# A change to a kernel

A Trainium2 kernel in raw Bass. Each change is traced through the code before it is run; then its result is given, and at the end why.

## The inputs

From the reference program:

~~~python
D_MODEL = 1024
BATCH = 1
SEQ = 512
DEPTH = 1
DEC_BATCH = 8
DEC_SEQ = 4
PAST_LEN = 1024
PAGE_SIZE = 128
NSA_HEADS = 16
NSA_GROUPS = 4
NSA_HPG = NSA_HEADS // NSA_GROUPS
NSA_DK = D_MODEL // NSA_HEADS
CMP_BLOCK = 32
CMP_STRIDE = 16
CMP_HID = 4 * NSA_DK
SEL_BLOCK = 64
N_SEL = 16
WINDOW = 512
FORCE_BONUS = 1e4
N_KV_SLOTS = 4
DIFF_HEADS = 8
DIFF_DD = D_MODEL // (2 * DIFF_HEADS)
DIFF_DV = 2 * DIFF_DD
D_FF = 4 * D_MODEL
NUM_BUCKETS = 32
MAX_DISTANCE = 128
Q_BLOCK = 128
EPS = 1e-6
NEG_INF = -1e30
TINY = 1e-30
SPLIT_SIZES = (NSA_HEADS * NSA_DK, 6 * NSA_GROUPS * NSA_DK, 3 * NSA_HEADS,
               2 * DIFF_HEADS * DIFF_DD, 2 * DIFF_HEADS * DIFF_DD, DIFF_HEADS * DIFF_DV,
               D_MODEL, D_MODEL)
SPLIT_POINTS = tuple(int(v) for v in np.cumsum(SPLIT_SIZES)[:-1])
N_IN = int(sum(SPLIT_SIZES))
kernel_name = "nsa_diffattn_gated_hybrid_step"
~~~

The reference program's inputs, by name, type and shape:

~~~text
x_prompt: float32 [1, 512, 1024]
x_sample: float32 [8, 4, 1024]
cache_nsa_kv: float32 [1, 80, 128, 4, 4, 64]
cache_diff_kv: float32 [1, 80, 128, 2, 8, 128]
cache_nsa_win: float32 [1, 8, 512, 2, 4, 64]
page_table: int32 [8, 8]
rel_bias_table: float32 [32, 24]
attn_norm: float32 [1, 1024]
w_in: float32 [1, 1024, 7728]
nsa_q_gain: float32 [1, 64]
nsa_k_gain: float32 [1, 64]
cmp_pe_k: float32 [1, 32, 64]
cmp_w1_k: float32 [1, 2048, 256]
cmp_w2_k: float32 [1, 256, 64]
cmp_pe_v: float32 [1, 32, 64]
cmp_w1_v: float32 [1, 2048, 256]
cmp_w2_v: float32 [1, 256, 64]
diff_q_gain: float32 [1, 64]
diff_k_gain: float32 [1, 64]
lambda_q1: float32 [1, 64]
lambda_k1: float32 [1, 64]
lambda_q2: float32 [1, 64]
lambda_k2: float32 [1, 64]
diff_subln: float32 [1, 128]
w_o: float32 [1, 1024, 1024]
mlp_norm: float32 [1, 1024]
w_up: float32 [1, 1024, 4096]
w_down: float32 [1, 4096, 1024]
~~~

## The kernel

This version passes the check below. Parts that the changes do not touch are left out, as marked.

~~~python
import math
from contextlib import ExitStack
import numpy as np
import concourse.bass as bass
from concourse import mybir
from concourse.alu_op_type import AluOpType as ALU
F32 = mybir.dt.float32
F32R = mybir.dt.float32r
I32 = mybir.dt.int32
ACT = mybir.ActivationFunctionType
AX = mybir.AxisListType
P = 128
D_MODEL = 1024
SEQ = 512
DEC_B, DEC_T = 8, 4
N_DEC = DEC_B * DEC_T
# ... lines 17 to 20 left out
HEADS, GROUPS, DK = 16, 4, 64
HPG = HEADS // GROUPS
KVW = GROUPS * DK
CMP_BLOCK, CMP_STRIDE, CMP_HID = 32, 16, 256
SEL_BLOCK = 64
N_SLC = -(-(PAST + DEC_T) // SEL_BLOCK)
WINDOW = 512
DHEADS, DD, DV = 8, 64, 128
# ... lines 29 to 36 left out
QT = SEQ // P
TT = QT + 1
CW = 512
# ... lines 40 to 44 left out
    def __init__(self, eng, sem, base=0):
        self.eng, self.sem, self.base, self.n = eng, sem, base, 0
# ... lines 47 to 50 left out
class Space:
# ... lines 52 to 54 left out
    def sb(self, name, shape, dt=F32):
        return self.ctx.enter_context(self.nc.sbuf_tensor(f"{self.stage}_{name}", shape, dt))
    def ctx_sb(self, ctx, name, shape, dt=F32):
        return ctx.enter_context(self.nc.sbuf_tensor(f"{self.stage}_{name}", shape, dt))
    def ps(self, name, shape):
        return self.ctx.enter_context(self.nc.psum_tensor(f"{self.stage}_{name}", shape, F32))
    def sem(self, name):
        self.sems.append(self.nc.alloc_semaphore(f"{self.stage}_{name}"))
        return self.sems[-1]
# ... lines 64 to 66 left out
class Shared:
    def __init__(self, nc, ctx):
# ... lines 69 to 81 left out
        self.win_in = [s.sem(f"win_in{k}") for k in range(WINDOW // P)]
# ... lines 83 to 97 left out
    def early(self, ctx):
# ... lines 99 to 103 left out
        self.win = s.ctx_sb(ctx, "win", [P, 2, WINDOW // P, 2 * KVW])
# ... lines 105 to 107 left out
        self.kc = s.ctx_sb(ctx, "kc", [P, KVW])
# ... lines 109 to 116 left out
def constant_loads(sp, d, g):
# ... lines 118 to 120 left out
    for b in range(2):
        rows = slice(ROWS * b, ROWS * (b + 1))
        sp.dma_start(a.b_nsa[rows, :], d["decb"][0:HEADS].rearrange("h t k -> (h t) k")).then_inc(g.consts_in, 16)
        sp.dma_start(a.b_win[rows, :], d["decb"][0:HEADS, :, PAST - WINDOW:NCOL].rearrange("h t k -> (h t) k")
# ... lines 125 to 131 left out
def pair_rows(sp, d, g, i):
    tok = slice(2 * DEC_T * i + SEQ, 2 * DEC_T * (i + 1) + SEQ)
    sp.dma_start(g.ahead.qn, d["q"][tok, :]).then_inc(g.q_in, 16)
    sp.dma_start(g.ahead.qd, d["qd"][tok, :]).then_inc(g.q_in, 16)
    sp.dma_start(g.ahead.kc[:], d["kc_s"][P * i:P * (i + 1), :]).then_inc(g.kc_in, 16)
def page_values(sp, d, g, i):
    return [[sp.value_load(g.table[0:1, (2 * i + b) * N_PAGES + k:(2 * i + b) * N_PAGES + k + 1],
                           min_val=0, max_val=d["cache_nsa"].shape[0] - 1) for k in range(N_PAGES)] for b in range(2)]
def sel_load(sp, d, g, pages, ks):
    sel = g.big[:].rearrange("p b (k e) -> p b k e", k=N_PAGES)
    for k in ks:
# ... lines 143 to 152 stand in the diff
        sp.dma_start(g.ahead.dk[n][:, b, :], d["cache_diff"][bass.ds(pages[b][k], 1), :, 0:1024]
                     .rearrange("n p e -> (n p) e")).then_inc(g.dk_in[n], 16)
def prompt_rows(g):
    return g.big[:, 1, :].rearrange("p (t c) -> p t c", t=QT)
def closing_loads(sp, d, g):
    sp.dma_start(g.big[:, 0, :].rearrange("p (k c) -> p k c", k=KT),
# ... lines 159 to 161 left out
def page_rows(nc, g, d, dst, pair, block, s, arrived):
    rows = d["cache_nsa"].rearrange("n t (h e) -> (n t h) e", h=2)
    nc.gpsimd.indirect_dma_start(dst[:, 4 * block + s, :], None, rows,
                                 bass.IndirectOffsetOnAxis(ap=g.row_ids[:, 4 * pair + block, s:s + 1], axis=0)
                                 ).then_inc(arrived, 16)
def turned_blocks(dst):
    return dst.rearrange("p h g (b r) -> p b g h r", r=32)
def spread(ap, n):
    return bass.AP(tensor=ap.tensor, offset=ap.offset, ap=[[0, n]] + [list(x) for x in ap.ap][-1:])
# ... lines 171 to 181 left out
NC = len(CHUNKS)
# ... lines 183 to 186 left out
    return bass.AP(tensor=t.tensor, offset=t.offset, ap=[[BROW, HEADS + DHEADS], [1, BROW]])
def bias_strips(d, first, n):
    t = d["kc_s"]
    return bass.AP(tensor=t.tensor, offset=t.offset + first * BROW + BTOP - 384, ap=[[BROW, n], [-1, P], [1, STRIP]])
def project(nc, d, shared):
    with ExitStack() as ctx:
# ... lines 193 to 200 left out
        ssum = s.sb("ssum", [P, TT])
# ... lines 202 to 265 left out
        def _(sp):
# ... lines 267 to 289 left out
            for n, (c, t) in enumerate(units):
# ... lines 291 to 317 left out
                for dst, src in dests(c, t):
                    sp.dma_start(dst, src).then_inc(stored[n % 3], 16)
# ... lines 320 to 324 left out
        def _(act):
# ... lines 326 to 330 left out
            def square(t):
# ... lines 332 to 334 left out
                nc.scalar.activation(squares[:], x[:, t, :], ACT.Square, accum_out=ssum[:, t:t + 1]).then_inc(x_sq, 1)
# ... lines 336 to 351 left out
            nc.scalar.activation(rstd[:], ssum[:], ACT.Sqrt).then_inc(x_sq, 1)
# ... lines 353 to 362 left out
            for n, (c, t) in enumerate(units):
                kind = CHUNKS[c][1] if c < NC else "gate"
                cols = 48 if c == NC else (CW if t < QT else P)
# ... lines 366 to 374 left out
                if kind in ("query", "key", "key_value"):
# ... lines 376 to 381 left out
                    nc.scalar.activation(stat[0:a, n_sq % 2, 1, 0:b // DK], stat[0:a, n_sq % 2, 0, 0:b // DK],
                                         ACT.Sqrt).then_inc(rooted, 1)
# ... lines 384 to 393 left out
        def _(pool):
# ... lines 395 to 408 left out
            pages = shared.first[:].rearrange("p (q e) -> p q e", q=CMP_STRIDE)
# ... lines 410 to 414 left out
        def _(dve):
# ... lines 416 to 419 left out
            nc.vector.memset(ssum[:], 1.0).then_inc(ssum_set, 1)
# ... lines 421 to 442 left out
            nc.vector.tensor_scalar(ssum[:], ssum[:], 1.0 / D_MODEL, EPS, ALU.mult, ALU.add).then_inc(x_rstd, 1)
# ... lines 444 to 459 left out
            for n, (c, t) in enumerate(units):
                kind = CHUNKS[c][1] if c < NC else "gate"
                cols = CW if t < QT else P
# ... lines 463 to 619 left out
def compress(nc, d, shared):
    with ExitStack() as ctx:
# ... lines 622 to 645 left out
        turned, x_hi, x_lo = s.sem("turned"), s.sem("x_hi"), s.sem("x_lo")
# ... lines 647 to 665 left out
        def _(sp):
            def store(n):
# ... lines 668 to 671 left out
                else:
                    sp.dma_start(d["kc_p" if n % 2 == 0 else "vc_p"], out[0:CHP, n % 2, :]).then_inc(stored[n % 2], 16)
# ... lines 674 to 679 left out
            for a in range(4):
                sp.dma_start(raw[0][32 * a:32 * a + CHP, 0:4, :], nsa_p_tokens[a, :, :, 0:2 * KVW]).then_inc(prompt_in, 16)
# ... lines 682 to 703 left out
        def _(act):
# ... lines 705 to 721 left out
            def norm(n):
# ... lines 723 to 726 left out
                nc.scalar.activation(sq[0:r, :], pc[0:r, 0, 0:KVW], ACT.Square).then_inc(squared, 1)
                act.wait_ge(summed, n + 2)
                nc.scalar.activation(stat[0:r, 1, :], stat[0:r, 0, :], ACT.Sqrt).then_inc(rooted, 1)
# ... lines 730 to 749 left out
        def _(dve):
# ... lines 751 to 769 left out
            def lay_out(v):
# ... lines 771 to 777 left out
                src = raw[pair % 2].rearrange("p (b s) e -> p b s e", b=4)
                for s2 in range(2):
                    nc.vector.transpose(turned_blocks(laid[v % 2][:, 2 * s2:2 * s2 + 2, :, :]),
                                        src[:, :, 2 * jh + s2, KVW * k:KVW * (k + 1)]).then_inc(laid_out, 1)
            def lay_prompt(k):
# ... lines 783 to 786 left out
                nc.vector.transpose(laid_p[k].rearrange("p (s h) (g r) -> p s g h r", h=2, r=CHP),
                                    raw[0][:, 0:4, KVW * k:KVW * (k + 1)]).then_inc(laid_out, 1)
# ... lines 789 to 801 left out
            def rows(n):
# ... lines 803 to 806 left out
                if k:
                    nc.vector.tensor_copy(out[0:r, 1, :], pc[0:r, 1, 0:KVW]).then_inc(out_ready, 1)
# ... lines 809 to 839 left out
            for k in range(2):
                dve.wait_ge(turned, k + 1)
# ... lines 842 to 847 left out
        def _(pe):
# ... lines 849 to 879 left out
            for v in range(HALVES):
# ... lines 881 to 890 left out
                for j in range(4):
                    jp = 4 * jh + j
                    for ht in range(2):
# ... lines 894 to 907 left out
                        slot = 2 * j + ht
# ... lines 909 to 928 left out
            def hidden_turned(k):
# ... lines 930 to 932 left out
                ins.then_inc(turned, 1)
# ... lines 934 to 940 left out
HEADS_AT_ONCE = 4
# ... lines 942 to 950 left out
def load_head(sp, d, g, h, u):
    tok = lambda ap: ap.rearrange("(t p) c -> p t c", p=P)
    cols = lambda slot: bass.ds(h * P + slot * 1024, P)
    dq, dk, dv, dstrip = head_places(g)
    for dst, src in ((dq[:, u, :, :], tok(d["qd"][0:SEQ, cols(0)])), (dk[:, u, :, :], tok(d["diff_p"][:, cols(0)])),
                     (dv[:, u, :, :], tok(d["diff_p"][:, cols(1)])),
                     (dstrip[:, u, :], d["toep"][bass.ds(h + HEADS, 1), :, 0:SEQ].rearrange("h p x -> (h p) x"))):
        sp.dma_start(dst, src).then_inc(g.h_in[u], 16)
# ... lines 959 to 963 left out
def prompt_attention(nc, d, shared):
    with ExitStack() as ctx:
        s = Space(nc, ctx, "pa")
        q = s.sb("q", [P, 2, QT, HPG * DK])
        ks = s.sb("ks", [P, 2, QT, 2, DK])
        kw = s.sb("kw", [P, 2, QT, 2, DK])
# ... lines 970 to 985 stand in the diff
        q_t = s.sb("q_t", [P, 2, SEQ])
        keys = s.sb("keys", [P, 4, SEQ])
        kc_t = s.sb("kc_t", [P, 2, CHP])
        sc = s.sb("sc", [P, 6, 2, SEQ])
        p_t = s.sb("p_t", [P, 2, 2, SEQ])
        nmax = s.sb("nmax", [P, 6, 2])
# ... lines 992 to 994 left out
        cmp_max = s.sb("cmp_max", [P, QT * HPG])
        cmp_coef = s.sb("cmp_coef", [P, QT * HPG])
        mix = s.sb("mix", [P, 8, 3])
        part = s.sb("part", [P, 2, 2, DK])
        oa = s.sb("oa", [P, 2, QT, HPG * DK])
        ob = s.sb("ob", [P, QT, DHEADS, DV])
        ssum = s.sb("ssum", [P, QT * DHEADS])
        merge = s.sb("merge", [P, 2, QT, HPG * DK])
        osq = merge[:, 0, :, :].rearrange("p t (h e) -> p (t h) e", e=DV)
        ident = shared.ident
        lam, lv, gain = shared.ahead.lam, shared.lv, shared.gain
        ps_s = s.ps("ps_s", [P, 4, CW])
        ps_t = s.ps("ps_t", [P, 2, CW])
# ... lines 1008 to 1013 stand in the diff
        wide_done, wide_copied = s.sem("wide_done"), s.sem("wide_copied")
        blocks_zeroed, cmp_ready, cmp_probs = s.sem("blocks_zeroed"), s.sem("cmp_ready"), s.sem("cmp_probs")
        copied = {"act": s.sem("copied_act"), "dve": s.sem("copied_dve")}
        combined, step_sem, lam_dot, lam_exp = s.sem("combined"), s.sem("dve_step"), s.sem("lam_dot"), s.sem("lam_exp")
        oa_out = [s.sem(f"oa_out{u}") for u in range(2)]
        pool_step = s.sem("pool_step")
        o_sq, o_root, ob_scale = s.sem("o_sq"), s.sem("o_root"), s.sem("ob_scale")
        merge_in, merged = s.sem("merge_in"), s.sem("merged")
# ... lines 1022 to 1028 stand in the diff
            def __init__(self, n):
                h, t = divmod(n, QT)
                self.n, self.h, self.t, self.u, self.width, self.tile = n, h, t, h % HEADS_AT_ONCE, P * (t + 1), n
                self.opens_tile, self.closes_tile = True, True
                self.needs = [("q", h, 0), ("k", h, 0)] if t == 0 else []
                self.lhs = [q_t[x, h % 2, P * t:P * (t + 1)] for x in HALF]
                self.rhs = [keys[x, h % 2, 0:self.width] for x in HALF]
                self.bias = [dstrip[:, self.u, P * (QT - 1 - t):SEQ]] * 2
# ... lines 1037 to 1043 left out
        def q_place(g, hp):
            return q_t[:, hp, :] if g % 2 else q_more[:, hp, :]
        class Branch:
            def __init__(self, n):
# ... lines 1048 to 1054 left out
                if r == 0:
                    self.needs += [("k", DHEADS + g, 0), ("k", DHEADS + g, 1)]
                first, at = P * (QT - 1 - t), 2 * (1 - g % 2)
                v = (vs, vw)[br]
# ... lines 1059 to 1062 left out
                self.bias = [strip[:, self.u, 2 * hp + x, first:SEQ] for x in range(2)]
# ... lines 1064 to 1067 left out
                self.wide = ps_o[:, self.tile % 2, 0:2 * P].rearrange("p (h c) -> p h c", h=2)
                self.wide_part = self.wide[HALF[br], :, :]
        UNITS = [Head(n) if n < NH else Branch(n) for n in range(N)]
        LAG = 4
        FILL = {}
        for h in range(1, DHEADS):
# ... lines 1074 to 1085 stand in the diff
            for n in (j - LAG, j - LAG + 1):
                if 0 <= n < N:
                    TURN_ORDER += UNITS[n].turns
# ... lines 1089 to 1095 stand in the diff
        VALUES_AFTER = {n: [n - 2] for n in range(2, NH)}
        VALUES_AFTER[NH - 1] = [NH - 3, NH - 2]
        VALUES_AFTER[NH] = [NH - 1]
        assert sorted(sum(VALUES_AFTER.values(), [])) == list(range(NH))
        def free_level(x):
            return (wide_done, x.m) if x.m else (valued, NH)
        def place_of(x):
            kind, h, half = x
            if kind == "q":
                return q_t[:, h % 2, :] if h < DHEADS else q_place(h - DHEADS, half)
            if kind == "cp":
                return cmp_t
            if kind == "k":
                return keys[:, h % 2 if h < DHEADS else 2 * (1 - (h - DHEADS) % 2) + half, :]
            return kc_t[:, (h - DHEADS) % 2, :]
        @block.sync
        def _(sp):
            def tok(ap):
# ... lines 1114 to 1137 stand in the diff
            constant_loads(sp, d, shared)
            pair_rows(sp, d, shared, 0)
            shared.pages = [page_values(sp, d, shared, i) for i in range(2)]
            sp.wait_ge(combined, NH)
            sel_load(sp, d, shared, shared.pages[0], range(N_PAGES))
            for k in range(KEYS_AHEAD):
                key_load(sp, d, shared, shared.pages[0], 0, k)
            sp.wait_ge(o_sq, 1)
# ... lines 1146 to 1153 stand in the diff
                    sp.dma_start(tok(d["oa"][0:SEQ, at:at + P]), oa[:, g % 2, :, P * hp:P * (hp + 1)]).then_inc(oa_out[g % 2], 16)
                if g + 1 < GROUPS:
                    load_merge(g + 1)
            for u in range(2):
                sp.wait_ge(oa_out[u], 32 * (GROUPS // 2))
        @block.gpsimd
        def _(pool):
            pool.wait_ge(combined, NH)
            step = Chain(pool, pool_step)
            for t in range(QT):
                for h in range(0, DHEADS, 2):
# ... lines 1165 to 1170 left out
                step(nc.gpsimd.tensor_scalar(ssum[:, DHEADS * t:DHEADS * (t + 1)], osq[:, :, 0], 1.0 / DV, EPS, ALU.mult, ALU.add))
                for h in range(0, DHEADS, 2):
                    step(nc.gpsimd.tensor_tensor(ob[:, t, h:h + 2, :], ob[:, t, h:h + 2, :],
                                                 gain[:].unsqueeze(1).to_broadcast([P, 2, DV]), ALU.mult))
            nc.gpsimd.nop().then_inc(o_sq, 1)
            pool.wait_ge(ob_scale, 1)
            for g in range(GROUPS):
# ... lines 1178 to 1185 left out
                for hp in range(2):
                    for t in range(QT):
                        mine = oa[:, g % 2, t, P * hp:P * (hp + 1)]
                        pool.wait_ge(combined, NH + 2 * QT * g + QT * hp + t + 1)
# ... lines 1190 to 1192 left out
        def _(pe):
            def stand():
                pe.sem_inc(begun_pe, 1)
            def place(x):
                r = TURN[x]
                if r >= 2:
                    pe.wait_ge(copied[copier[r - 2]], copies[r - 2])
                return ps_t[:, r % 2, :]
            def of(entry):
                return copied[copier[TURN[entry]]], copies[TURN[entry]]
            def compressed(x):
# ... lines 1204 to 1209 stand in the diff
                    stand()
                    pe.wait_ge(*of(("c", h, 0)))
                elif kind == "cp":
                    pe.wait_ge(cmp_probs, g + 1)
                else:
                    pe.wait_ge(*of(("cp", h, 0)))
                stand()
                bank = place(x)
                if kind == "cs":
# ... lines 1219 to 1225 left out
                elif kind == "cp":
                    for r in range(QT):
                        ins = pe.transpose(bank[:, P * r:P * (r + 1)], cmp_p[:, P * r:P * (r + 1)], ident[:])
# ... lines 1229 to 1232 left out
                ins.then_inc(turned, 1)
            def fill(x):
# ... lines 1235 to 1238 left out
                if h < DHEADS:
                    if kind == "q":
                        pe.wait_ge(h_in[h % HEADS_AT_ONCE], 16 * H_LOADS * (h // HEADS_AT_ONCE + 1))
                        stand()
                    src = [(dq if kind == "q" else dk)[:, h % HEADS_AT_ONCE, t, :] for t in range(QT)]
                else:
                    g, u = h - DHEADS, (h - DHEADS) % 2
                    if kind == "q" and half == 0:
                        pe.wait_ge(g_in[u], 16 * G_LOADS * (g // 2 + 1))
                        stand()
                    if kind == "q":
                        src = [q[:, u, t, P * half:P * (half + 1)] for t in range(QT)]
                    elif kind == "k":
                        src = [(ks, kw)[half][:, u, t, :, :].rearrange("p a e -> p (a e)") for t in range(QT)]
                    else:
                        src = [kc[:, u, :, :].rearrange("p a e -> p (a e)")]
# ... lines 1255 to 1258 left out
                ins.then_inc(turned, 1)
            def scores(x):
                for need in x.needs:
                    pe.wait_ge(copied[copier[TURN[need]]], copies[TURN[need]])
# ... lines 1263 to 1268 left out
            def turn(x):
                for a, entry in enumerate(x.turns):
# ... lines 1271 to 1279 left out
                    ins.then_inc(turned, 1)
# ... lines 1281 to 1298 left out
            def values(x):
# ... lines 1300 to 1302 left out
                for a, entry in enumerate(x.turns):
                    pe.wait_ge(copied[copier[TURN[entry]]], copies[TURN[entry]])
# ... lines 1305 to 1326 left out
        def _(act):
            def exps(x):
                for a in range(2):
                    act.wait_ge(scored, 2 * x.n + a + 1)
                    tile = sc[:, x.n % 6, a, 0:x.width]
                    nc.scalar.activation(tile, tile, ACT.Exp, scale=-1.0, bias=nmax[:, x.n % 6, a:a + 1],
                                         accum_out=x.sums[a]).then_inc(probs, 1)
            def fill_copy(x):
                r = TURN[x]
                act.wait_ge(turned, r + 1)
                if x[0] == "cp" and x[1] > DHEADS:
                    act.wait_ge(turned, TURN["co", x[1] - 1, 1] + 1)
                out = place_of(x)
                nc.scalar.activation(out, ps_t[:, r % 2, 0:out.shape[1]], ACT.Copy).then_inc(copied["act"], 1)
            def wide_copy(x):
                act.wait_ge(wide_done, x.m + 1)
                if x.m:
                    act.wait_ge(valued, NH + x.m)
                nc.scalar.activation(o_t[:], x.wide, ACT.Copy).then_inc(wide_copied, 1)
            def copy(x):
                r = TURN[x.turns[0]]
                act.wait_ge(turned, r + 1)
                if x.n >= NH:
                    act.wait_ge(*free_level(x))
                elif x.free_level > 0:
                    act.wait_ge(valued, x.free_level)
                rows, w = x.values[0].shape[0], P * len(x.values)
# ... lines 1354 to 1385 stand in the diff
                dve.wait_ge(turned, r + 1)
                if g and half == 0:
                    dve.wait_ge(turned, TURN["cp", h - 1, 0] + 1)
                base = strip[:, g % 2, half, CMP_BLOCK - 1:CMP_BLOCK]
                bias = bass.AP(tensor=base.tensor, offset=base.offset,
                               ap=[list(base.ap[0]), [P, QT], [2 * STRIP, 2], [CMP_STRIDE, CHP]])
                dve.sem_inc(begun, 1)
# ... lines 1393 to 1401 stand in the diff
                nc.vector.tensor_tensor(rows, rows, cmp_max[:].unsqueeze(2).to_broadcast([P, QT * HPG, CHP]),
                                        ALU.subtract).then_inc(cmp_ready, 1)
            def cmp_sums(g):
                dve.wait_ge(cmp_probs, g + 1)
                step(nc.vector.tensor_reduce(cmp_coef[:], cmp_p.rearrange("p (n c) -> p n c", c=CHP), AX.X, ALU.add))
                step(nc.vector.tensor_scalar(cmp_coef[:], cmp_coef[:], TINY, None, ALU.max))
                step(nc.vector.reciprocal(cmp_coef[:], cmp_coef[:]))
                for r in range(QT):
                    mine = cmp_coef[:, HPG * r:HPG * (r + 1)]
                    step(nc.vector.tensor_tensor(mine, mine, gates[:, g % 2, QT - 1 - r, 0:3 * HPG:3], ALU.mult))
            def cmp_outputs(x):
                kind, h, half = x
                g, r = h - DHEADS, TURN[x]
                dve.wait_ge(turned, r + 1)
                dve.wait_ge(combined, NH + 2 * QT * g)
                dve.sem_inc(begun, 1)
                pair = slice(2 * half, 2 * half + 2)
                nc.vector.tensor_tensor(cmp_o[:, pair, :, :], ps_t[:, r % 2, :].rearrange("p (t h e) -> p t h e", t=2, h=HPG),
                                        cmp_coef[:, 2 * HPG * half:2 * HPG * (half + 1)].rearrange("p (t h) -> p t h", t=2)
                                        .unsqueeze(3).to_broadcast([P, 2, HPG, DK]), ALU.mult).then_inc(copied["dve"], 1)
# ... lines 1422 to 1427 left out
            def score(x):
                dve.wait_ge(scores_mm, x.n + 1)
                if x.n >= 6:
                    dve.wait_ge(turned, TURN[UNITS[x.n - 6].turns[-1]] + 1)
# ... lines 1432 to 1436 left out
            def fill_copy(x):
                r = TURN[x]
                dve.wait_ge(turned, r + 1)
                out = place_of(x)
                nc.vector.tensor_copy(out, ps_t[:, r % 2, 0:out.shape[1]]).then_inc(copied["dve"], 1)
            def copy(x):
                r = TURN[x.turns[1]]
                dve.wait_ge(turned, r + 1)
                dve.wait_ge(*free_level(x))
                rows, w = x.values[0].shape[0], P * len(x.values)
                nc.vector.tensor_copy(x.p_t[1][0:rows, 0:w], ps_t[0:rows, r % 2, 0:w]).then_inc(copied["dve"], 1)
# ... lines 1448 to 1459 left out
            def combine_head(x):
                dve.wait_ge(valued, x.n + 1)
                nc.vector.tensor_scalar(ob[:, x.t, x.h, :], x.out[0], mix[:, x.n % 8, 0:1], None, ALU.mult).then_inc(combined, 1)
            def scale_branches(x):
                dve.wait_ge(probs, 2 * x.n + 2)
                out = coef[:, x.m % 4, :].rearrange("p (h b) -> p h b", h=2)
                mine = gates[:, x.u, x.t, 6 * x.hp:6 * x.hp + 6].rearrange("p (h b) -> p h b", h=2)[:, :, 1:3]
                step(nc.vector.tensor_scalar(out, rsum[:, x.m % 8, :, 0:2], TINY, None, ALU.max))
                step(nc.vector.reciprocal(out, out))
                step(nc.vector.tensor_tensor(out, out, mine, ALU.mult))
            def combine_branches(x):
                dve.wait_ge(valued, NH + x.m + 1)
# ... lines 1472 to 1479 left out
                nc.vector.tensor_tensor(oa[:, x.u, x.t, P * x.hp:P * (x.hp + 1)].rearrange("p (h e) -> p h e", h=2),
                                        part[:, :, 0, :], cmp_o[:, QT - 1 - x.t, 2 * x.hp:2 * x.hp + 2, :],
                                        ALU.add).then_inc(combined, 1)
            fill_copy(("k", 0, 0))
            for j in range(0, N + LAG + 2, 2):
                for n in (j - 8, j - 7):
                    if 0 <= n < NH - 2:
                        combine_head(UNITS[n])
                if j < N:
                    score(UNITS[j])
                if 0 <= j - 2 < NH:
                    mix_maps(j - 2)
                for x in FILL.get(j, []):
                    if x[0] == "cs":
                        cmp_scores(x)
                    elif x[0] == "co":
# ... lines 1496 to 1520 stand in the diff
PAIRS = DEC_B // 2
ROWS = P // 2
NCOL = PAST + DEC_T
CMPS = ROWS
C_GROUP, C_STACK, C_IDX, C_WIN, C_MAP, C_NSA, C_DIFF = 0, 128, 192, 209, 213, 215, 343
C_ALL = 855
def decode_constants():
    c = np.zeros((P, C_ALL + 8), np.float32)
    for r in range(P):
        b, x = divmod(r, ROWS)
        h, t = divmod(x, DEC_T)
        for y in range(ROWS):
            c[r, C_GROUP + ROWS * b + y] = float(x // (HPG * DEC_T) == y // (HPG * DEC_T) and y % DEC_T == t)
# ... lines 1534 to 1541 left out
        half, dh = (r // 32) % 2, (r % 32) // DEC_T
# ... lines 1543 to 1548 left out
    shared = np.clip(np.minimum(c0 + CMP_BLOCK, s0 + SEL_BLOCK) - np.maximum(c0, s0), 0, None)
# ... lines 1550 to 1568 left out
def decode_attention(nc, d, shared):
    with ExitStack() as ctx:
        s = Space(nc, ctx, "de")
        sel = shared.big[:].rearrange("p b (k e) -> p b k e", k=N_PAGES)
        ahead = shared.ahead
        win, dk, qn, qd, kc = ahead.win, ahead.dk, ahead.qn, ahead.qd, ahead.kc
# ... lines 1575 to 1586 left out
        slot = s.sb("slot", [P, 4, CW])
# ... lines 1588 to 1610 left out
        q_in, kc_in, sel_in, win_in, dk_in, consts_in = (
# ... lines 1612 to 1615 left out
        turned, few_mm, few_read, scores_mm, scored = (
            s.sem(n) for n in ("turned", "few_mm", "few_read", "scores_mm", "scored"))
        copied = {"act": s.sem("copied_act"), "dve": s.sem("copied_dve")}
# ... lines 1619 to 1621 left out
        o_sq, o_root, nsa_out, diff_out = s.sem("o_sq"), s.sem("o_root"), s.sem("nsa_out"), s.sem("diff_out")
# ... lines 1623 to 1626 left out
        STEPS = decode_steps()
        N = len(STEPS)
        AT = {x: g for g, x in enumerate(STEPS)}
        SEL0, SEL1, WIN0, DIF0, DIF1 = range(5)
        NG = 5
        LAST = [("sel", 3, 0), ("sel", 7, 0), ("win", 3, 0), ("dif", 3, 3), ("dif", 7, 3)]
        GROUP_OF = {}
        for x, (kind, a, b) in enumerate((("sel", 0, 4), ("sel", 4, 8), ("win", 0, 4), ("dif", 0, 4), ("dif", 4, 8))):
# ... lines 1635 to 1638 left out
        pairs = range(PAIRS)
# ... lines 1640 to 1642 left out
        FEW_A = {AT[i, "win_n", 0, 0] + 3: i for i in pairs}
        FEW_B = {AT[i, "dif_n", 0, 3] + 3: i for i in pairs}
        after = lambda table, n: {g + n: i for g, i in table.items()}
        EXP_CMP, GROUP_AT, PG_STEP, SHARE_AT, IMP_STEP = (after(FEW_A, n) for n in (1, 3, 5, 6, 8))
# ... lines 1647 to 1686 left out
        def _(sp):
            def load_new(i):
                new = slice(2 * DEC_T * i, 2 * DEC_T * (i + 1))
                split = lambda ap: ap.rearrange("(b t) e -> t b e", b=2)
                sp.dma_start(sel_n, split(d["nsa_s"][new, 2 * KVW:4 * KVW])).then_inc(new_in, 16)
# ... lines 1692 to 1694 left out
            def load_new_v(i):
                sp.dma_start(vc[:], d["vc_s"][P * i:P * (i + 1), :]).then_inc(new_v_in, 16)
                with nc.allow_non_contiguous_dma("three gates of a head"):
                    for b in range(2):
                        at = 2 * DEC_T * i + SEQ + DEC_T * b
# ... lines 1700 to 1706 left out
            def load_v(pages, i, k):
                if i:
                    sp.wait_ge(dv_read, N_PAGES * (i - 1) + k + 1)
                for b in range(2):
                    sp.dma_start(dv[:, b, k, :], d["cache_diff"][bass.ds(pages[b][k], 1), :, 1024:2048]
                                 .rearrange("n p e -> (n p) e")).then_inc(dv_in[k], 16)
            def load_k(pages, i, k):
                n = N_PAGES * i + k - KEY_PAGES
                if n >= 0:
# ... lines 1716 to 1722 stand in the diff
            for i in range(PAIRS - 1):
                if i:
                    shared.pages.append(page_values(sp, d, shared, i + 1))
                pages, following = shared.pages[i:i + 2]
                sp.wait_ge(q_turned, i + 1)
                sp.wait_ge(turned, AT[i, "cmp", 0, 0] + 1)
                pair_rows(sp, d, shared, i + 1)
                for k in range(6):
                    load_v(pages, i, k)
                load_k(pages, i, 4)
                load_v(pages, i, 6)
                load_k(pages, i, 5)
                load_v(pages, i, 7)
# ... lines 1736 to 1739 left out
                load_k(pages, i, 6)
# ... lines 1741 to 1747 left out
            i, pages = PAIRS - 1, shared.pages[PAIRS - 1]
# ... lines 1749 to 1778 left out
        def _(pe):
            def stand():
                pe.sem_inc(begun_pe, 1)
            def turn(g):
                i, kind, k, m = STEPS[g]
                bank = ps_t[:, g % 4, :]
                if kind in ("sel", "win"):
                    src, arrived = (sel, sel_in) if kind == "sel" else (win, win_in)
# ... lines 1787 to 1791 left out
                elif kind in ("sel_n", "win_n", "dif_n"):
                    src = {"sel_n": sel_n, "win_n": win_n, "dif_n": dk_n}[kind]
# ... lines 1794 to 1814 left out
                elif kind == "p_sel" or kind == "p_win":
# ... lines 1816 to 1818 left out
                    for x in range(4):
                        cols = slice(P * (4 * k + x), P * (4 * k + x + 1))
# ... lines 1821 to 1834 left out
                ins.then_inc(turned, 1)
            def multiply(g):
                i, kind, k, m = STEPS[g]
                tile = slot[:, g % 4, :]
                pe.wait_ge(copied[owner[g]], level[g])
# ... lines 1840 to 1957 left out
        def _(act):
# ... lines 1959 to 1962 left out
            for g in range(TAIL):
                if g < N and owner[g] == "act":
                    act.wait_ge(turned, g + 1)
                    for rows, cols in pieces(g):
                        ins = nc.scalar.activation(slot[rows, g % 4, cols], ps_t[rows, g % 4, cols], ACT.Copy)
                    ins.then_inc(copied["act"], 1)
# ... lines 1969 to 1976 left out
                if g in ROOT_AT:
                    act.wait_ge(o_sq, 2 * ROOT_AT[g] + 2)
                    nc.scalar.activation(rr[:, 7:8], rr[:, 6:7], ACT.Sqrt).then_inc(o_root, 1)
# ... lines 1980 to 1982 left out
        def _(dve):
            step = Chain(dve, step_sem)
            def stand():
                dve.sem_inc(begun, 1)
# ... lines 1987 to 1997 left out
            def read(i, x):
# ... lines 1999 to 2001 left out
                if x in (SEL0, SEL1):
                    cols = slice(CW * x, CW * (x + 1))
                    nc.vector.tensor_tensor(s_sel[:, cols], bank, b_nsa[:, cols], ALU.add).then_inc(scored, 1)
# ... lines 2005 to 2008 left out
                else:
                    k = x - DIF0
                    cols = slice(CW * k, CW * (k + 1))
# ... lines 2012 to 2057 left out
            for g in range(TAIL):
                if g < N and owner[g] == "dve":
                    dve.wait_ge(turned, g + 1)
                    for rows, cols in pieces(g):
                        ins = nc.vector.tensor_copy(slot[rows, g % 4, cols], ps_t[rows, g % 4, cols])
                    ins.then_inc(copied["dve"], 1)
# ... lines 2064 to 2079 left out
                if g in CHOOSE_AT:
                    i = CHOOSE_AT[g]
                    dve.wait_ge(imp_mm, i + 1)
                    dve.wait_ge(scored, NG * i + SEL1 + 1)
# ... lines 2084 to 2120 left out
                if g in DIFF_AT:
# ... lines 2122 to 2129 left out
                    nc.vector.tensor_reduce(rr[:, 6:7], part[:, 0:DV], AX.X, ALU.add).then_inc(o_sq, 1)
                    dve.wait_ge(o_sq, 2 * i + 1)
                    nc.vector.tensor_scalar(rr[:, 6:7], rr[:, 6:7], 1.0 / DV, EPS, ALU.mult, ALU.add).then_inc(o_sq, 1)
                if g in DIFF_END:
                    i = DIFF_END[g]
                    dve.wait_ge(o_root, i + 1)
# ... lines 2136 to 2141 left out
PAIR = TOKENS // 2
def finish(nc, d, shared):
    with ExitStack() as ctx:
# ... lines 2145 to 2159 left out
        more = [w[N_DEC * k:N_DEC * (k + 1), 1, :].rearrange("p (j c) -> p j c", j=4) for k in range(2)]
# ... lines 2161 to 2166 left out
        ssum = s.sb("ssum", [P, TT])
# ... lines 2168 to 2176 left out
        merged, normed_out, turned, t_hi, t_lo = (s.sem(n) for n in ("merged", "normed", "turned", "t_hi", "t_lo"))
# ... lines 2178 to 2196 left out
        TURNS = [(what, t, k) for what, t in (("o", 0), ("o", 1), ("o", 2), ("o", 3), ("h", 0), ("o", 4), ("h", 1), ("h", 2),
                                              ("h", 3), ("h", 4)) for k in range(2)]
        TURN = {x: r for r, x in enumerate(TURNS)}
# ... lines 2200 to 2209 left out
        Y_PARTS = (slice(0, CW), slice(CW, D_MODEL - P))
        Y_LAST = slice(D_MODEL - P, D_MODEL)
        @block.sync
        def _(sp):
            def load(n):
                if n >= 2:
                    sp.wait_ge(w_split, n - 1)
                src, k = piece(n)
                sp.dma_start(w[:, n % 2, :].rearrange("p (k c) -> p k c", k=k), src).then_inc(w_in[n % 2], 16)
            def load_rows(t):
                src = d["x_prompt"][P * t:P * (t + 1), :] if t < QT else d["x_sample"]
                sp.dma_start(h[0:rows(t), t, :], src).then_inc(h_in[t], 16)
# ... lines 2222 to 2229 left out
            for k in range(2):
                for j, name in enumerate(("ga", "oa", "gb", "ob")):
                    sp.dma_start(more[k][:, j, :], d[name][SEQ:TOKENS, CW * k:CW * (k + 1)]).then_inc(sample_in[k], 16)
            load(0)
            sp.wait_ge(turned, TURN["o", QT, 1] + 1)
            for n in range(1, N_ALL):
                load(n)
            for part, cols in enumerate(Y_PARTS):
                for t in range(TT):
                    sp.wait_ge(y_ready, TT * part + t + 1)
                    dst = d["y_prompt"][P * t:P * (t + 1), cols] if t < QT else d["y_sample"][:, cols]
                    sp.dma_start(dst, h[0:rows(t), t, cols]).then_inc(y_out, 16)
# ... lines 2242 to 2247 left out
        def _(pool):
# ... lines 2249 to 2252 left out
            for b in range(DEC_B):
                pool.wait_ge(w_hi, 3 + 3 * b)
                pool.dma_start(d["win_s"][b, 0:WINDOW - DEC_T, :], d["cache_win"][b, DEC_T:WINDOW, :]).then_inc(window_kept, 16)
            pool.wait_ge(window_kept, 16 * DEC_B)
        @block.scalar
        def _(act):
# ... lines 2259 to 2269 left out
            def high_parts(what, t):
                for k in range(2):
                    r = TURN[what, t, k]
                    act.wait_ge(turned, r + 1)
# ... lines 2274 to 2276 left out
            def root(t):
# ... lines 2278 to 2280 left out
                nc.scalar.activation(squares[0:rows(t), :], h[0:rows(t), t, :], ACT.Square,
                                     accum_out=ssum[0:rows(t), t:t + 1]).then_inc(h_sq, 1)
# ... lines 2283 to 2324 left out
        def _(dve):
# ... lines 2326 to 2349 left out
            def norm(t, k):
                v = 2 * t + k
                if v >= 2:
                    dve.wait_ge(turned, TURN["h", (v - 2) // 2, k] + 1)
                if v == 0:
                    dve.wait_ge(turned, TURN["o", 1, 1] + 1)
# ... lines 2356 to 2418 left out
            def add_rows(part):
                cols = Y_PARTS[part]
                for t in range(TT):
# ... lines 2422 to 2424 left out
                    nc.vector.tensor_tensor(hv, ps[0:rows(t), q % 4, 0:cols.stop - cols.start], hv, ALU.add).then_inc(y_ready, 1)
# ... lines 2426 to 2471 left out
        def _(pe):
            def turn(what, t):
                n = rows(t)
                for k in range(2):
                    r = TURN[what, t, k]
                    if what == "h":
                        pe.wait_ge(normed_out, 2 * t + k + 1)
                        src = normed[k][0:n, :]
                    elif t < QT:
                        pe.wait_ge(o_in[t], 16)
                        src = o_rows[:, t, CW * k:CW * (k + 1)]
                    else:
                        pe.wait_ge(merged, k + 1)
                        src = more[k][:, 0, :]
# ... lines 2486 to 2490 left out
                    ins.then_inc(turned, 1)
            def project_rows(t, half):
                tok = slice(P * t, P * t + rows(t))
                out = ps[0:rows(t), bank_of(t, half), :]
                pe.wait_ge(t_lo, TURN["o", t, 1] + 1)
# ... lines 2496 to 2523 left out
            def product(o, k, n_k, b, hi, lo, a_hi, a_lo):
                tok = slice(PAIR * b, PAIR * (b + 1))
# ... lines 2526 to 2562 left out
            def turn_last_y():
# ... lines 2564 to 2568 left out
                pe.transpose(ps[0:N_DEC, (q + 1) % 4, 0:P], yt[:, KT - 1, SEQ:TOKENS], ident[:]).then_inc(y_turned, 1)
            pe.wait_ge(w_split, 1)
            pe.wait_ge(t_lo, TURN["h", 2, 1] + 1)
# ... lines 2572 to 2613 left out
        shared = Shared(nc, ctx)
# ... lines 2615 to 2669 left out
~~~

## The check

Each version is built for the chip and then run in the instruction-level simulator with its race detector on. The run must end, and the outputs must be finite and agree with the reference within bounds. A version can fail by a data race, a semaphore race, a deadlock, NaN or inf, wrong values, a read of memory that it has not written, or a refusal by the build. The simulator fills memory that was never written with NaN and refuses most reads of bytes that still belong to an earlier tile. The race detector takes semaphore waits and drains, with what follows from them, as order. Queue order serves between TensorE's matmuls and transposes, except in the row-tile case below; on another engine it does not order a compute instruction's write after an earlier compute instruction's read, whatever the distance. It also counts as data races, when nothing orders them, two engines on one PSUM bank and 32-partition quadrant, reads included; two matmuls from different row tiles of one tiling mode into one bank and quadrant; and two Pool instructions in which different Q7 cores both read or both write the same 16 partitions, the cores being counted from each operand's start partition. A wait on an engine's compute instruction covers its earlier compute instructions. Most reads of SBUF or PSUM bytes last written under another tensor's name are refused, padding included.

## Change 1, to the kernel above

~~~diff
--- before.py
+++ after.py
@@ -143,10 +143,12 @@
         for b in range(2):
             sp.dma_start(sel[:, b, k, :], d["cache_nsa"][bass.ds(pages[b][k], 1), :, 2 * KVW:4 * KVW]
                          .rearrange("n p e -> (n p) e")).then_inc(g.sel_in[k], 16)
+def win_page(sp, d, g, i, b, k):
+    sp.dma_start(g.ahead.win[:, b, k, :], d["cache_win"][2 * i + b, P * k:P * (k + 1), :]).then_inc(g.win_in[k], 16)
 def win_load(sp, d, g, i):
     for k in range(WINDOW // P):
         for b in range(2):
-            sp.dma_start(g.ahead.win[:, b, k, :], d["cache_win"][2 * i + b, P * k:P * (k + 1), :]).then_inc(g.win_in[k], 16)
+            win_page(sp, d, g, i, b, k)
 def key_load(sp, d, g, pages, i, k):
     n = (N_PAGES * i + k) % KEY_PAGES
     for b in range(2):
@@ -970,16 +972,13 @@
         kc = s.sb("kc", [CHP, 2, 2, DK])
         vs = s.sb("vs", [P, 2, QT, DK])
         vw = s.sb("vw", [P, 2, QT, DK])
-        lent, at = shared.ahead.win[:].rearrange("p b k e -> p (b k e)"), 0
-        borrowed = []
-        for size in (2 * SEQ, HPG * P, HPG * P, 2 * KVW, QT * KVW, 2 * P):
-            borrowed.append(lent[:, at:at + size])
-            at += size
-        q_more = borrowed[0].rearrange("p (h c) -> p h c", h=2)
-        cmp_p, cmp_t = borrowed[1], borrowed[2]
-        v_blocks = borrowed[3].rearrange("p (u c) -> p u c", u=2)
-        cmp_o = borrowed[4].rearrange("p (t h e) -> p t h e", t=QT, h=HPG)
-        o_t = borrowed[5].rearrange("p (h c) -> p h c", h=2)
+        lent = shared.ahead.win[:].rearrange("p b k e -> p (b k e)")
+        page = lambda n, pages=1: lent[:, CW * n:CW * (n + pages)]
+        q_more = page(0, 2).rearrange("p (h c) -> p h c", h=2)
+        cmp_p, cmp_t, blocks = page(2), page(3), page(4)
+        v_blocks = blocks.rearrange("p (u c) -> p u c", u=2)
+        cmp_o = page(6, 2).rearrange("p (t h e) -> p t h e", t=QT, h=HPG)
+        o_t = s.sb("o_t", [P, 2, P])
         strip = s.sb("strip", [P, 2, HPG, STRIP])
         gates = s.sb("gates", [P, 2, QT, HPG * 3])
         dq, dk, dv, dstrip = head_places(shared)
@@ -1008,6 +1007,7 @@
         ps_o = s.ps("ps_o", [P, 2, CW])
         begun, begun_pe = s.sem("begun"), s.sem("begun_pe")
         g_in = [s.sem(f"g_in{u}") for u in range(2)]
+        v_in = [s.sem(f"v_in{u}") for u in range(2)]
         h_in = shared.h_in
         scores_mm, scored, probs, mixed, turned, valued = (
             s.sem(n) for n in ("scores_mm", "scored", "probs", "mixed", "turned", "valued"))
@@ -1022,7 +1022,7 @@
         block = ctx.enter_context(nc.Block())
         NH, NG = DHEADS * QT, 2 * QT * 2
         N = NH + GROUPS * NG
-        G_LOADS, H_LOADS = 11 + HPG, 4
+        G_LOADS, V_LOADS, H_LOADS = 7, 4 + HPG, 4
         HALF = [slice(DK * x, DK * (x + 1)) for x in range(2)]
         first_of = lambda g: NH + NG * g
         class Head:
@@ -1074,12 +1074,10 @@
             FILL[QT * h - 2] = [("q", h, 0), ("k", h, 0)]
         for g in range(GROUPS):
             b, x = first_of(g), DHEADS + g
-            FILL[b - 4] = [("q", x, 0), ("k", x, 0)]
-            FILL[b - 2] = [("k", x, 1), ("c", x, 0), ("q", x, 1)]
-            FILL[b] = [("cs", x, 0), ("cs", x, 1)]
-            FILL[b + 4] = [("cp", x, 0)]
-            FILL[b + 6] = [("co", x, 0), ("co", x, 1)]
-        EXP_CMP, SUM_CMP = ({first_of(g) + n: g for g in range(GROUPS)} for n in (2, 4))
+            for n, more in ((-10, [("q", x, 0)]), (-8, [("k", x, 0)]), (-6, [("k", x, 1), ("c", x, 0)]), (-4, [("q", x, 1)]),
+                            (-2, [("cs", x, 0), ("cs", x, 1)]), (4, [("cp", x, 0)]), (6, [("co", x, 0), ("co", x, 1)])):
+                FILL[b + n] = FILL.get(b + n, []) + more
+        MAX_CMP, EXP_CMP, SUM_CMP = ({first_of(g) + n: g for g in range(GROUPS)} for n in (0, 2, 4))
         TURN_ORDER = [("q", 0, 0), ("k", 0, 0)]
         for j in range(0, N + LAG, 2):
             TURN_ORDER += FILL.get(j, [])
@@ -1089,7 +1087,7 @@
         TURN = {x: r for r, x in enumerate(TURN_ORDER)}
         def copier_of(x):
             kind, h, half = x
-            early = kind in ("k", "c") and 0 < h <= DHEADS
+            early = kind in ("k", "c") and h > 0
             return "act" if kind in ("q", "cp") or early or (kind == "p" and half == 0) else "dve"
         copier = [copier_of(x) for x in TURN_ORDER]
         copies = [copier[:r + 1].count(copier[r]) for r in range(len(TURN_ORDER))]
@@ -1114,24 +1112,31 @@
                 return ap.rearrange("(t p) c -> p t c", p=P)
             def load_group(g, u):
                 q_cols, cols = bass.ds(g * HPG * DK, HPG * DK), lambda slot: bass.ds(g * DK + slot * KVW, DK)
-                pairs = [(q[:, u, :, :], tok(d["q"][0:SEQ, q_cols])), (vs[:, u, :, :], tok(d["nsa_p"][:, cols(3)])),
+                pairs = [(q[:, u, :, :], tok(d["q"][0:SEQ, q_cols]))]
+                for k in range(2):
+                    pairs += [(ks[:, u, :, k, :], tok(d["nsa_p"][:, cols(2)])), (kw[:, u, :, k, :], tok(d["win_p"][:, cols(0)])),
+                              (kc[:, u, k, :], d["kc_p"][:, cols(0)])]
+                assert len(pairs) == G_LOADS
+                for dst, src in pairs:
+                    sp.dma_start(dst, src).then_inc(g_in[u], 16)
+            def load_values(g, u):
+                cols = lambda slot: bass.ds(g * DK + slot * KVW, DK)
+                pairs = [(vs[:, u, :, :], tok(d["nsa_p"][:, cols(3)])),
                          (vw[:, u, :, :], tok(d["win_p"][:, cols(1)])),
                          (strip[:, u, :, :], d["toep"][bass.ds(g * HPG, HPG), :, :].rearrange("h p x -> p h x")),
                          (gates[:, u, :, :], tok(d["g"][0:SEQ, bass.ds(g * HPG * 3, HPG * 3)]))]
-                for k in range(2):
-                    pairs += [(ks[:, u, :, k, :], tok(d["nsa_p"][:, cols(2)])), (kw[:, u, :, k, :], tok(d["win_p"][:, cols(0)])),
-                              (kc[:, u, k, :], d["kc_p"][:, cols(0)])]
                 pairs += [(v_blocks[CHP * h:CHP * (h + 1), u, DK * h:DK * (h + 1)], d["vc_p"][:, cols(0)]) for h in range(HPG)]
-                assert len(pairs) == G_LOADS
+                assert len(pairs) == V_LOADS
                 for n, (dst, src) in enumerate(pairs):
                     if g == 0 and n == len(pairs) - HPG:
                         sp.wait_ge(blocks_zeroed, 1)
-                    sp.dma_start(dst, src).then_inc(g_in[u], 16)
+                    sp.dma_start(dst, src).then_inc(v_in[u], 16)
             def load_merge(g):
                 for k, name in enumerate(("ga", "gb")):
                     sp.dma_start(merge[:, k, :, :], tok(d[name][0:SEQ, HPG * DK * g:HPG * DK * (g + 1)])).then_inc(merge_in, 16)
-            load_group(0, 0)
-            load_group(1, 1)
+            for g in range(2):
+                load_group(g, g)
+                load_values(g, g)
             for h in range(HEADS_AT_ONCE, DHEADS):
                 sp.wait_ge(combined, QT * (h - HEADS_AT_ONCE + 1))
                 load_head(sp, d, shared, h, h % HEADS_AT_ONCE)
@@ -1146,8 +1151,14 @@
             load_merge(0)
             for g in range(GROUPS):
                 if g + 2 < GROUPS:
+                    sp.wait_ge(turned, TURN["q", DHEADS + g, 1] + 1)
+                    load_group(g + 2, g % 2)
                     sp.wait_ge(combined, NH + 2 * QT * (g + 1))
-                    load_group(g + 2, g % 2)
+                    load_values(g + 2, g % 2)
+                if g + 1 == GROUPS:
+                    sp.wait_ge(copied["dve"], copies[TURN["co", DHEADS + g, 1]])
+                    for n in range(6):
+                        win_page(sp, d, shared, 0, *divmod(n, WINDOW // P))
                 for hp in range(2):
                     sp.wait_ge(merged, 2 * QT * g + QT * (hp + 1))
                     at = HPG * DK * g + P * hp
@@ -1204,6 +1215,8 @@
                 kind, h, half = x
                 g, u = h - DHEADS, (h - DHEADS) % 2
                 if kind == "cs":
+                    pe.wait_ge(v_in[u], 16 * V_LOADS * (g // 2 + 1))
+                    stand()
                     pe.wait_ge(*of(("q", h, 0)))
                     stand()
                     pe.wait_ge(*of(("q", h, 1)))
@@ -1354,32 +1367,44 @@
                 nc.scalar.activation(x.p_t[0][0:rows, 0:w], ps_t[0:rows, r % 2, 0:w], ACT.Copy).then_inc(copied["act"], 1)
             fill_copy(("q", 0, 0))
             for j in range(0, N + LAG + 2, 2):
-                if j < N:
-                    exps(UNITS[j])
-                if NH <= j - LAG - 2 < N:
-                    wide_copy(UNITS[j - LAG - 1])
+                fills = [x for x in FILL.get(j, []) if copier_of(x) == "act"]
+                if j - LAG >= NH:
+                    for x in fills:
+                        fill_copy(x)
+                    if j < N:
+                        exps(UNITS[j])
+                    if NH <= j - LAG - 2:
+                        wide_copy(UNITS[j - LAG - 1])
+                    if j in EXP_CMP:
+                        act.wait_ge(cmp_ready, EXP_CMP[j] + 1)
+                        nc.scalar.activation(cmp_p, cmp_p, ACT.Exp).then_inc(cmp_probs, 1)
+                    for n in (j - LAG, j - LAG + 1):
+                        if n < N:
+                            copy(UNITS[n])
+                    if j < N:
+                        exps(UNITS[j + 1])
+                    if j == NH + NG + 6:
+                        act.wait_ge(o_sq, 1)
+                        nc.scalar.activation(ssum[:], ssum[:], ACT.Sqrt).then_inc(o_root, 1)
+                    continue
+                exps(UNITS[j])
                 if j in EXP_CMP:
                     act.wait_ge(cmp_ready, EXP_CMP[j] + 1)
                     nc.scalar.activation(cmp_p, cmp_p, ACT.Exp).then_inc(cmp_probs, 1)
-                for x in FILL.get(j, []):
-                    if copier_of(x) == "act":
-                        fill_copy(x)
+                for x in fills:
+                    fill_copy(x)
                 if 0 <= j - LAG < N:
                     copy(UNITS[j - LAG])
-                if j < N:
-                    exps(UNITS[j + 1])
+                exps(UNITS[j + 1])
                 if j == 0:
                     act.wait_ge(lam_dot, 1)
                     nc.scalar.activation(lam[:, 1:3], lam[:, 1:3], ACT.Exp).then_inc(lam_exp, 1)
                 if 0 <= j - LAG + 1 < N:
                     copy(UNITS[j - LAG + 1])
-                if j == NH + NG + 6:
-                    act.wait_ge(o_sq, 1)
-                    nc.scalar.activation(ssum[:], ssum[:], ACT.Sqrt).then_inc(o_root, 1)
         @block.vector
         def _(dve):
             step = Chain(dve, step_sem)
-            nc.vector.memset(borrowed[3], 0.0).then_inc(blocks_zeroed, 1)
+            nc.vector.memset(blocks, 0.0).then_inc(blocks_zeroed, 1)
             def cmp_scores(x):
                 kind, h, half = x
                 g, r = h - DHEADS, TURN[x]
@@ -1393,9 +1418,8 @@
                 nc.vector.tensor_tensor(cmp_p.rearrange("p (t h c) -> p t h c", t=QT, h=HPG)[:, :, half::2, :],
                                         ps_t[:, r % 2, 0:2 * CHP * QT].rearrange("p (t h c) -> p t h c", t=QT, h=2), bias,
                                         ALU.add).then_inc(copied["dve"], 1)
-                if half == 0:
-                    return
-                dve.wait_ge(copied["dve"], copies[r])
+            def cmp_most(g):
+                dve.wait_ge(copied["dve"], copies[TURN["cs", DHEADS + g, 1]])
                 rows = cmp_p.rearrange("p (n c) -> p n c", c=CHP)
                 step(nc.vector.tensor_reduce(cmp_max[:], rows, AX.X, ALU.max))
                 step(nc.vector.tensor_scalar(cmp_max[:], cmp_max[:], -1e29, None, ALU.max))
@@ -1496,25 +1520,24 @@
                         cmp_outputs(x)
                     elif copier_of(x) == "dve":
                         fill_copy(x)
-                if j in SUM_CMP:
-                    cmp_sums(SUM_CMP[j])
-                if NH <= j - LAG < N:
-                    copy(UNITS[j - LAG])
-                if j - LAG == NH:
-                    combine_head(UNITS[NH - 2])
                 if j < N:
                     score(UNITS[j + 1])
                 if j == 0:
                     lambdas()
-                if NH <= j - LAG + 1 < N:
+                if NH <= j - LAG < N:
+                    copy(UNITS[j - LAG])
+                    if j - LAG == NH:
+                        combine_head(UNITS[NH - 2])
+                    scale_branches(UNITS[j - LAG + 1])
                     copy(UNITS[j - LAG + 1])
-                if j - LAG == NH:
-                    combine_head(UNITS[NH - 1])
-                for n in (j - LAG, j - LAG + 1):
-                    if NH <= n < N and UNITS[n].closes_tile:
-                        scale_branches(UNITS[n])
+                    if j - LAG == NH:
+                        combine_head(UNITS[NH - 1])
                 if NH <= j - LAG - 2 < N:
                     combine_branches(UNITS[j - LAG - 1])
+                if j in MAX_CMP:
+                    cmp_most(MAX_CMP[j])
+                if j in SUM_CMP:
+                    cmp_sums(SUM_CMP[j])
                 if j == NH + NG + 8:
                     dve.wait_ge(o_root, 1)
                     nc.vector.reciprocal(ssum[:], ssum[:]).then_inc(ob_scale, 1)
@@ -1716,7 +1739,8 @@
                     sp.wait_ge(turned, AT[n // N_PAGES, "dif", n % N_PAGES, 3] + 1)
                 key_load(sp, d, shared, pages, i, k)
             load_new(0)
-            win_load(sp, d, shared, 0)
+            for n in range(6, 8):
+                win_page(sp, d, shared, 0, *divmod(n, WINDOW // P))
             for k in range(KEYS_AHEAD, KEY_PAGES):
                 load_k(shared.pages[0], 0, k)
             load_new_v(0)
~~~

### Trace

1. Hunks in order.
- `win_page` is factored out of `win_load`: buffer `win`, semaphore `win_in[k]`.
- Borrowed views become whole 512-column pages of `win`. `o_t` becomes its own tensor.
- `v_in` is added. `G_LOADS` is 7 and `V_LOADS` is 4 + HPG.
- `FILL` moves q, k, c and cs earlier. `MAX_CMP` is new. `copier_of` gives every k and c with h > 0 to ACT.
- Sync splits `load_group` and `load_values`, and issues six win pages at the last group. PE waits on `v_in` at cs.
- ACT and DVE loops are reordered, and `cmp_most` is split from `cmp_scores`.
- Decode loads only pages 6 and 7 first.

2. Do the views fit and stay apart? `win` is [P, 2, 4, 512], so 8 pages. q_more has 0-1, cmp_p 2, cmp_t 3, blocks 4, cmp_o 6-7, and page 5 is idle. Sizes 1024, 512, 512, 512 and 1024 match the reshapes. `o_t` is 1 KiB per partition and ACT writes it first. The space total cannot be formed; growth is 1 KiB.

3. Load counts: `load_group` has 1 + 3·2 = 7 pairs. `load_values` has 4 + 4 = 8. PE waits `16 * G_LOADS * (g // 2 + 1)` at q half 0, and `16 * V_LOADS * (g // 2 + 1)` at cs. Can a second batch mix with the first wait? The second group batch follows `turned` of q(8,1), after PE's wait. The second value batch follows `combined` NH+8. Both are ordered.

4. WAR on the group buffers. Fill order within a group is q0 (−10), k0 (−8), k1 and c (−6), q1 (−4). `sp.wait_ge(turned, TURN["q", DHEADS + g, 1] + 1)` names the last PE read of q, ks, kw and kc. Values, strip, gates and v_blocks wait for `combined` NH+8(g+1), after the group's DVE work and its PE values. Closed.

5. Who orders strip and gates before DVE reads? PE waits `v_in` at cs, position b−2, ahead of the scores of unit b. DVE waits `turned` or `scores_mm` from later PE instructions. A transitive order exists.

6. `FILL` for g=0, NH=32: keys 22, 24, 26, 28, 30, 36, 38. Heads already own 22 (h=6) and 26 (h=7), and `.get(...) + more` appends. For g=1, b=48: 38, 40, 42, 44, 46, 52, 54. Key 38 also holds co of g=0; co precedes q(9,0), since g=0 is appended first. `TURN_ORDER` uses the same lists.

7. Targets overwritten too early? g=0 writes q_more and keys 2-3 while heads use q_t and keys 0-1. g=1 writes q_t and keys 0-1 from position 38, after the last head score (31). g=2 writes q_more from b1+6, after group 0's scores. kc_t alternates. ACT waits `turned` of a PE fill behind those reads. These close.

8. Do the copy counts match engine order? `copies` follows TURN_ORDER: fills of j, then j−4, then j−3. ACT does fills, copy(j−4), copy(j−3) in both branches. DVE does fills, copy, copy. Match.

9. cmp chain on DVE. cs(g) at b−2 writes cmp_p after `turned` of cp(g−1). `cmp_most` at b waits copied["dve"] for cs half 1, a later instruction than the last `cmp_max` read, so RAW and WAR close. ACT Exp at b+2 waits `cmp_ready`. `cmp_sums` at b+4 waits `cmp_probs`. Outputs at b+6 read cmp_coef. Is the last step covered? `step(...)` receives an instruction already issued, so the chain's wait can only follow it; the body of Chain is left out. `cmp_outputs` waits `combined` NH+8g; combine at j=b+4 handles unit b−1, so the level exists.

10. cmp_o RAW: at j=b+6 `cmp_outputs` comes first, then the steps of `scale_branches`, then the first combine of the group (unit b+1). A wait on those steps covers the earlier write.

11. Loop bounds. The last j is N+4: wide_copy takes unit N−1, copies have `n < N`, exps have `j < N`. In the ACT tail branch j < NH+4, so unguarded exps are in range. `NH <= j - LAG - 2` begins at NH+6. The Sqrt at NH+22 lies in the new branch. DVE's copy(j−3) shares the bound of the even j−4.

12. Deadlock through DVE order: score(j+1) now precedes copy(j−4). score(j+1) needs PE's scores, and turn(j−3) needs copy(j−4). If PE issues scores(j+1) after turn(j−3) there is a cycle; if it issues them after turn(j−4), there is none. PE's main loop is left out. The old DVE order, score(j+1) between the two copies, fits scores between the turns.

13. At j=NH+4 DVE copy(NH) precedes combine_head(NH−2). It waits `valued` NH, needing values(NH−1), whose ps_o bank by parity was freed by combine_head(NH−3) in the loop head. Unit NH's values need combine_head(NH−2), which follows only copy(NH). No cycle shown.

14. ACT now runs fills before wide_copy(j−5). A cycle would need PE to wait `wide_copied` for that pair before issuing fill(j). That order is in omitted lines and nothing printed shows it. cp at b+4 needs `cmp_probs` from ACT at b+2, which is earlier.

15. Sync progress. load_group(2) needs only q(8,1) turned and `o_sq`, before PE's need at NH+22. load_values(2) needs combined NH+8, reached at DVE j=NH+20; cs(2) is at NH+30. load_group(3) follows merged 8, hence `ob_scale` at NH+24 and Pool's group-0 work; the need is at NH+38. load_values(3) needs NH+16, reached at NH+36, before NH+46. No cycle.

16. Early win pages. After copied["dve"] for co(11,1): cmp_p was read by cmp_sums and cp; cmp_t and v_blocks by co matmuls; q_more last by group 2 scores, earlier on PE. Group 3 uses q_t. cmp_o, pages 6-7, is still read by combines and is not among pages 0-5. `divmod(n, 4)` gives b, k at offset n. Decode adds (1,2) and (1,3), so each `win_in[k]` reaches 32 for pair 0, as before.

17. Weighing: no printed line yields a certain fault. The riskiest new access is the sync DMA into pages 0-5 of `win` during the last group, closed by `sp.wait_ge(copied["dve"], copies[TURN["co", DHEADS + g, 1]])`. The remaining doubt is a queue cycle through PE's unprinted order. The forecast is a pass.

Verdict before the run: it passes the check (chance of passing: 75 in 100).

### Result

The version passed the check.

## Why change 1 passed

A near version failed with a data race:

~~~text
RaceCondition: Single-core race (core 0)
WRITE(all_win) without proper synchronization with prior op READ(all_win) which is DVE instruction #1114, but this WRITE is only synchronized with DVE instructions through #1113. The current op is SDMA packets on HWDGE queue of SP (qSPDynamicHW) engines 0,1,2,3,4,5,6,7,8,9,10,11,12,13,14,15 (#358 on engine 0).
Prior Instruction I-9391 : DVE TensorReduce wait:S[pa_cmp_probs]>=4 out=[dt.float32@pa_cmp_coef_set:[[16, 128], [1, 16]]] in=[dt.float32@all_win_set+1024:[[4096, 128], [32, 16], [1, 32]]] op=AluOpType.add axis=AxisListType.X  update:S[pa_dve_step]++1
[cut]
~~~

From that version to this one:

~~~diff
--- before.py
+++ after.py
@@ -1157,5 +1157,5 @@
                     load_values(g + 2, g % 2)
                 if g + 1 == GROUPS:
-                    sp.wait_ge(turned, TURN["co", DHEADS + g, 1] + 1)
+                    sp.wait_ge(copied["dve"], copies[TURN["co", DHEADS + g, 1]])
                     for n in range(6):
                         win_page(sp, d, shared, 0, *divmod(n, WINDOW // P))
~~~

The riskiest new access is the sync queue's write of six pages of `win` while the last group of prompt attention still runs. Page 2 is `cmp_p`. `cmp_sums` reads it on VectorE at position b+4, and PE's `co` waits for ACT's copy of `cp`, which does not depend on `cmp_sums`. The wait in `place` is for the copy of the turn two places earlier, and for `co` half 1 that is a VectorE copy issued before `cmp_sums`.

The near version waited on `turned` for `co` (11,1), a PE count. PE finishing `co` does not show that the VectorE reduction has read `cmp_p`. The message names that pair: the write of `all_win` against DVE #1114, a TensorReduce into `pa_cmp_coef` at offset 1024 (page 2), with DVE covered only through #1113.

This version waits with `sp.wait_ge(copied["dve"], copies[TURN["co", DHEADS + g, 1]])`. That count belongs to `cmp_outputs` at b+6, later on VectorE than `cmp_sums`. By the check's stated rule, a wait on an engine's compute instruction covers its earlier compute instructions, so the reduction is ordered. The same instruction waited for `turned` of `co`, which covers PE's reads of `cmp_t`, `v_blocks` and, for group 2, `q_more`. `cmp_o`, read by later combines, is in pages 6 and 7, which decode loads afterwards.

The trace in hindsight. The forecast was right. Step 16 decided it: it named the last reader of `cmp_p` on VectorE, `cmp_sums`, and the one on PE, `cp`, and found the `copied["dve"]` wait after them, with `cmp_o` outside pages 0 to 5. Steps 12, 13 and 14 rested on PE's left-out main loop, and steps 9 and 10 on the left-out body of `Chain`. The pass settles for the simulator that none of those doubts is a deadlock or a race; it shows nothing about a chip.

To carry over. When a DMA refills a buffer lent to an earlier stage, list every engine that reads or writes each lent page and check that the wait reaches each of them. A count from PE's last use does not cover a VectorE reduction that PE never waited for.
